# Narrowing the carried-key and inter-tile query work of the chunked linear attention to the tiles that use it

A Trainium2 kernel in raw Bass, reviewed for correctness before it was run.

## The reference

~~~python
import jax, jax.numpy as jnp
from jax import lax
import numpy as np
D_MODEL = 1024
BATCH = 1
SEQ = 512
DEPTH = 1
GLA_HEADS = 4
GLA_QK = D_MODEL // 2
GLA_V = D_MODEL
GLA_DK = GLA_QK // GLA_HEADS
GLA_DV = GLA_V // GLA_HEADS
GLA_LOWRANK = 16
GLA_LOGIT_NORM = 16.0
HGRN_EXPAND = 128
HGRN_HEADS = D_MODEL // HGRN_EXPAND
HGRN_K = D_MODEL
HGRN_V = D_MODEL
HGRN_DV = HGRN_V // HGRN_HEADS
D_FF = ((8 * D_MODEL // 3 + 255) // 256) * 256
CONV_W = 3
CHUNK = 64
EPS = 1e-6
IN_SIZES = (GLA_QK, GLA_QK, GLA_V, GLA_V, GLA_LOWRANK,
            HGRN_K, HGRN_K, HGRN_V, HGRN_V, D_MODEL, D_MODEL)
D_IN = sum(IN_SIZES)
kernel_name = "hybrid_gla_hgrn2_convffn_adaln"
def rmsnorm(x, w):
    x32 = x.astype(jnp.float32)
    return x32 * lax.rsqrt(jnp.mean(x32 * x32, axis=-1, keepdims=True) + EPS) * w.astype(jnp.float32)
def chunk_gated_linear_attn(q, k, v, log_g, scale):
    B, T, H, dk = q.shape
    dv = v.shape[-1]
    N = T // CHUNK
    def blk(t):
        return t.astype(jnp.float32).reshape(B, N, CHUNK, H, t.shape[-1]).transpose(0, 3, 1, 2, 4)
    q, k, v, log_g = blk(q) * scale, blk(k), blk(v), blk(log_g)
    b = jnp.cumsum(log_g, axis=3)
    b_ref = b[..., CHUNK // 2 - 1:CHUNK // 2, :]
    b_last = b[..., -1:, :]
    causal = jnp.tril(jnp.ones((CHUNK, CHUNK), dtype=bool))
    scores = jnp.einsum('bhnik,bhnjk->bhnij', q * jnp.exp(b - b_ref), k * jnp.exp(b_ref - b))
    scores = jnp.where(causal, scores, 0.0)
    o_intra = jnp.einsum('bhnij,bhnjv->bhniv', scores, v)
    chunk_state = jnp.einsum('bhnjk,bhnjv->bhnkv', k * jnp.exp(b_last - b), v)
    chunk_decay = jnp.exp(b_last[..., 0, :])
    def step(S, inp):
        d, u = inp
        return d[..., None] * S + u, S
    _, S_prev = lax.scan(step, jnp.zeros((B, H, dk, dv), jnp.float32),
                         (jnp.moveaxis(chunk_decay, 2, 0), jnp.moveaxis(chunk_state, 2, 0)))
    S_prev = jnp.moveaxis(S_prev, 0, 2)
    o_inter = jnp.einsum('bhnik,bhnkv->bhniv', q * jnp.exp(b), S_prev)
    return (o_intra + o_inter).transpose(0, 2, 3, 1, 4).reshape(B, T, H, dv)
def token_mixer(h, w_in, w_gk2, b_gk2, gla_norm_w, lb, hgrn_norm_w, w_out):
    B, T, _ = h.shape
    proj = h @ w_in
    idx = np.cumsum(np.array(IN_SIZES))[:-1].tolist()
    gq, gk, gv, gg, glr, hq, hf, hi, hg, ma, mb = jnp.split(proj, idx, axis=-1)
    def heads(t, n):
        return t.reshape(B, T, n, t.shape[-1] // n)
    log_alpha = jax.nn.log_sigmoid((glr @ w_gk2 + b_gk2).astype(jnp.float32)) / GLA_LOGIT_NORM
    o_a = chunk_gated_linear_attn(heads(gq, GLA_HEADS), heads(gk, GLA_HEADS), heads(gv, GLA_HEADS),
                                  heads(log_alpha, GLA_HEADS), GLA_DK ** -0.5)
    y_a = (rmsnorm(o_a, gla_norm_w) * jax.nn.silu(heads(gg, GLA_HEADS))).reshape(B, T, GLA_V)
    sf = jax.nn.sigmoid(hf.astype(jnp.float32))
    f = lb + (1.0 - lb) * sf
    key = (1.0 - lb) * jax.nn.sigmoid(-hf.astype(jnp.float32))
    o_b = chunk_gated_linear_attn(heads(jax.nn.silu(hq), HGRN_HEADS), heads(key, HGRN_HEADS),
                                  heads(hi, HGRN_HEADS), heads(jnp.log(f), HGRN_HEADS), HGRN_EXPAND ** -0.5)
    y_b = (rmsnorm(o_b, hgrn_norm_w) * jax.nn.silu(heads(hg, HGRN_HEADS))).reshape(B, T, HGRN_V)
    merged = jax.nn.sigmoid(ma) * y_a + jax.nn.sigmoid(mb) * y_b
    return merged @ w_out
def conv_ffn(h, w_up, conv_w, conv_b, w_down):
    u = h @ w_up
    u = lax.conv_general_dilated(u, conv_w[:, None, :].astype(u.dtype), window_strides=(1,),
                                 padding=[(CONV_W - 1, 0)],
                                 dimension_numbers=('NWC', 'WIO', 'NWC'),
                                 feature_group_count=2 * D_FF) + conv_b
    gate, up = jnp.split(u, 2, axis=-1)
    return (jax.nn.silu(gate) * up) @ w_down
def setup_inputs(seed: int = 0) -> dict:
    key = jax.random.key(seed)
    ks = jax.random.split(key, 20)
    def nrm(k, shape, scale):
        return jax.random.normal(k, shape, jnp.float32) * scale
    return {
        "x": nrm(ks[0], (BATCH, SEQ, D_MODEL), 1.0),
        "c": nrm(ks[1], (BATCH, D_MODEL), 1.0),
        "w_ada": nrm(ks[2], (DEPTH, D_MODEL, 6 * D_MODEL), 0.5 * D_MODEL ** -0.5),
        "b_ada": nrm(ks[3], (DEPTH, 6 * D_MODEL), 0.02),
        "norm_mix_w": 1.0 + nrm(ks[4], (DEPTH, D_MODEL), 0.02),
        "w_in": nrm(ks[5], (DEPTH, D_MODEL, D_IN), D_MODEL ** -0.5),
        "w_gk2": nrm(ks[6], (DEPTH, GLA_LOWRANK, GLA_QK), GLA_LOWRANK ** -0.5),
        "b_gk2": nrm(ks[7], (DEPTH, GLA_QK), 0.1),
        "gla_norm_w": 1.0 + nrm(ks[8], (DEPTH, GLA_DV), 0.02),
        "hgrn_lb": nrm(ks[9], (DEPTH + 1, HGRN_K), 0.1),
        "hgrn_norm_w": 1.0 + nrm(ks[10], (DEPTH, HGRN_DV), 0.02),
        "w_out": nrm(ks[11], (DEPTH, D_MODEL, D_MODEL), D_MODEL ** -0.5),
        "norm_ffn_w": 1.0 + nrm(ks[12], (DEPTH, D_MODEL), 0.02),
        "w_up": nrm(ks[13], (DEPTH, D_MODEL, 2 * D_FF), D_MODEL ** -0.5),
        "conv_w": nrm(ks[14], (DEPTH, CONV_W, 2 * D_FF), CONV_W ** -0.5),
        "conv_b": nrm(ks[15], (DEPTH, 2 * D_FF), 0.02),
        "w_down": nrm(ks[16], (DEPTH, D_FF, D_MODEL), D_FF ** -0.5),
        "final_norm_w": 1.0 + nrm(ks[17], (D_MODEL,), 0.02),
    }
def reference(x, c, w_ada, b_ada, norm_mix_w, w_in, w_gk2, b_gk2, gla_norm_w, hgrn_lb,
              hgrn_norm_w, w_out, norm_ffn_w, w_up, conv_w, conv_b, w_down, final_norm_w):
    out_dtype = x.dtype
    lb_all = jnp.cumsum(jax.nn.softmax(hgrn_lb.astype(jnp.float32), axis=0), axis=0)
    c_act = jax.nn.silu(c.astype(jnp.float32))
    h_res = x
    for l in range(DEPTH):
        ada = c_act @ w_ada[l] + b_ada[l]
        sh_a, sc_a, g_a, sh_f, sc_f, g_f = [t[:, None, :] for t in jnp.split(ada, 6, axis=-1)]
        h = rmsnorm(h_res, norm_mix_w[l]) * (1.0 + sc_a) + sh_a
        h_res = h_res + g_a * token_mixer(h, w_in[l], w_gk2[l], b_gk2[l], gla_norm_w[l],
                                          lb_all[l], hgrn_norm_w[l], w_out[l])
        h = rmsnorm(h_res, norm_ffn_w[l]) * (1.0 + sc_f) + sh_f
        h_res = h_res + g_f * conv_ffn(h, w_up[l], conv_w[l], conv_b[l], w_down[l])
    return rmsnorm(h_res, final_norm_w).astype(out_dtype)
_drawn_inputs = setup_inputs
def setup_inputs(seed=0):
    import zlib
    import numpy as np
    out = dict(_drawn_inputs(seed))
    spreads = {}
    factors = {'b_ada': 2.736,
     'norm_mix_w': 8.0,
     'w_gk2': 2.728,
     'b_gk2': 8.0,
     'gla_norm_w': 27.145,
     'hgrn_lb': 8.0,
     'hgrn_norm_w': 22.985,
     'norm_ffn_w': 22.748,
     'conv_b': 21.99,
     'final_norm_w': 8.503}
    for name, (base, spread) in spreads.items():
        noise = np.random.default_rng([zlib.crc32(name.encode()), seed]).standard_normal(out[name].shape)
        drawn = base * np.exp(spread * noise) if base else spread * noise
        out[name] = __import__('jax').numpy.asarray(drawn.astype(out[name].dtype))
    for name, factor in factors.items():
        out[name] = (out[name] * factor).astype(out[name].dtype)
    return out
~~~

## The kernel before

This version passed the check below.

Parts that the change does not touch are left out, as marked.

~~~python
from contextlib import ExitStack
import concourse.bass as bass
from concourse import mybir
F32 = mybir.dt.float32
F32R = mybir.dt.float32r
BF16 = mybir.dt.bfloat16
U32 = mybir.dt.uint32
ALU = mybir.AluOpType
ACT = mybir.ActivationFunctionType
P = 128
D = 1024
T = 512
KT = D // P
TT = T // P
CHUNK = 64
NCH = T // CHUNK
GROUPS = 4
D_FF = 2816
FT = D_FF // P
GLA_QK, GLA_V, LOWRANK = 512, 1024, 16
GLA_DV = GLA_V // GROUPS
HGRN_DV = 128
LOGIT_NORM = 16.0
SCALE2 = 1.0 / 128
EPS = 1e-6
GQ, GK, GV, GG = 0, GLA_QK, 2 * GLA_QK, 2 * GLA_QK + GLA_V
GLR = GG + GLA_V
HQ = GLR + LOWRANK
HF, HI, HG, MA, MB = (HQ + i * D for i in range(1, 6))
VALUES = [(GV, 256), (GV + P, 256), (HI, 256), (HI + P, 256)]
REST = [(HF, 256), (HF + P, 256), (GG, 256), (GG + P, 256), (MA, 256), (MA + P, 256),
        (HQ, 256), (HQ + P, 256), (HG, 256), (HG + P, 256), (MB, 256), (MB + P, 256)]
UNITS_FIRST = VALUES + [(GQ, P), (GK, P)] + REST
UNITS = [(GQ, P), (GK, P)] + VALUES + REST
NU = len(UNITS)
U_MIX = 0
U_OUT = U_MIX + GROUPS * NU
U_UP = U_OUT + KT
U_DOWN = U_UP + 2 * FT
U_END = U_DOWN + FT
RING, RAW = 6, 3
AHEAD = 4
LAST = 18
S_A, S_HQ, S_B = 8, 12, 14
N_ACT, N_DVE = 16, 10
B_PROJ, B_MISC, B_STATE, B_O = 0, 2, 4, 6
V_BANKS = (0, 1, 4, 5)
OUT_BANKS = (0, 1, 4, 5)
TAKE_AFTER = (0, 1, 3, 5)
MISC_Z = 2
MISC_T = (2, 2, 3)
MISC_S = (3, 3, 2)
O_B = (6, 7, 2, 3)
GROUP_STATES = 3 * (TT - 1)
EARLY = 3 * P
M_LO = (7, 7, 8, 8, 8, 8, 9, 10)
V_BADA, V_NMIX, V_NFFN, V_CONVB, V_LB, V_BGK = 0, 48, 56, 64, 108, 124
V_TAP0, V_TAP1, V_TAP2 = 128, 172, 256
PIECES = KT // 2
SUMS_AFTER = {(0, 0): 1, (1, 2): 2, (3, 2): 3}
TURN_AFTER = {(0, 1): 1, (1, 3): 2, (3, 3): 3}
def slot(u):
    return u % RING
def raw_slot(u):
    return (u - AHEAD) % RAW
def raw_count(u):
    return (u - AHEAD) // RAW + 1
def act_count(n):
    return n + 1 if n < S_HQ else n - 1
def dve_count(n):
    return n - S_A + 1
def freed(n, first):
    m = n - RING
    if first and m < 4:
        return 4
    if m < 0:
        return 0
    for quad in (2, S_A, S_B):
        if quad <= m < quad + 4 and not (first and quad == 2):
            return quad + 4
    return m + 1
ADA_LOADS = {5: (0,), 6: (1,), 8: (2,), 9: (3,), 11: (4, 5), 15: (6,), 16: (7,)}
ADA_LOADS_FIRST = {8: (0,), 9: (1,), 10: (2,), 12: (3,), 14: (4,), 16: (5,), 17: (6,), 18: (7,)}
ADA_ROWS = (1, 2, 4, 5, 7, 8, 11, 15)
ADA_ROWS_FIRST = (5, 6, 7, 8, 11, 12, 13, 15)
HI_AT = {0: (2, 3, 4), 1: (5,), 3: (6,), 4: (7,), 6: (8, 9, 10), 7: (11,), 8: (12,), 9: (13,),
         12: (14, 15, 16), 13: (17,), 14: (18,), 15: (19,)}
HI_AT_FIRST = {1: (5,), 4: (6,), 5: (7, 8), 6: (9, 10), 7: (11,), 8: (12,), 9: (13,),
               12: (14, 15, 16), 13: (17,), 14: (18,), 15: (19,)}
def build(nc, x, c, w_ada, b_ada, norm_mix_w, w_in, w_gk2, b_gk2, gla_norm_w, hgrn_lb, hgrn_norm_w,
          w_out, norm_ffn_w, w_up, conv_w, conv_b, w_down, final_norm_w, out):
    ctx = ExitStack()
    with ctx:
        def sem(name):
            return ctx.enter_context(nc.semaphore(name))
        def sbuf(stack):
            def alloc(name, shape, dt=F32):
                return stack.enter_context(nc.sbuf_tensor(name, shape, dt))
            return alloc
        sb = sbuf(ctx)
        raw = sb("raw", [P, RAW, KT, P])
# ... lines 102 to 148 left out
        ks = sm("ks", [P, 2, T])
        qe = sm("qe", [P, 2, T])
        kp = sm("kp", [P, 2, T])
        bcum = sm("bcum", [P, 2, T])
        d_ref = sm("d_ref", [P, 2, T])
        d_last = sm("d_last", [P, 2, T])
        lg = sm("lg", [P, 2, T])
        key = sm("key", [P, 2, T])
        qry = sm("qry", [P, 2, T])
        decay = sm("decay", [P, 3, NCH])
        kx = sm("kx", [P, 2, TT, CHUNK])
        qx = sm("qx", [P, 2, TT, CHUNK])
        kT = sm("kT", [P, 2, TT, P])
        sT = sm("sT", [P, 2, TT, P])
        state = sm("state", [P, TT - 1, 2 * P])
# ... lines 164 to 182 left out
        gf_dram = nc.dram_tensor("gf_dram", [D], F32, kind="Internal").ap()
        xT_dram = nc.dram_tensor("xT_saved_dram", [P, KT, T], F32, kind="Internal").ap()
        ps = ctx.enter_context(nc.psum_tensor("ps", [P, 8, T], F32))
# ... lines 186 to 242 left out
        d_made = sem("d_made")
        exp_made = sem("exp_made")
        kd_made = sem("kd_made")
        qd_made = sem("qd_made")
        kk_made = sem("kk_made")
        qq_made = sem("qq_made")
        turned = sem("turned")
        kT_made = sem("kT_made")
# ... lines 251 to 290 left out
        fin_step = sem("fin_step")
        fsq_made = sem("fsq_made")
        frs_made = sem("frs_made")
        fin_weighed = sem("fin_weighed")
        fin_made = sem("fin_made")
        fin_last_act = sem("fin_last_act")
        fin_last_dve = sem("fin_last_dve")
        def unit_view(w):
            return w[0].rearrange("(k p) c -> p k c", p=P)
        win_v, wout_v, wup_v, wada_v = map(unit_view, (w_in, w_out, w_up, w_ada))
        wdown_v = w_down[0].rearrange("(f p) n -> f p n", p=P)
        def prod_wait(eng, g, n):
            m, gg = (n - 2, g) if n >= 2 else (n - 2 + NU, g - 1)
            if m < S_A:
                eng.wait_ge(taken_act, gg * N_ACT + act_count(m))
            else:
                eng.wait_ge(taken_dve, gg * N_DVE + dve_count(m))
        def u_of(w, t):
            if w == 0:
                return ps[:, B_STATE + t // 2, (t % 2) * 2 * P:(t % 2 + 1) * 2 * P]
            return ps[:, B_STATE + w - 1, t * P:(t + 1) * P]
        def by_chunk(ap, odd):
            return ap.rearrange("p (t c i) -> p t c i", c=2, i=CHUNK)[:, :, odd]
        def one_per_chunk(h, odd):
            return decay[:, h].rearrange("p (t c) -> p t c", c=2)[:, :, odd:odd + 1].to_broadcast([P, TT, CHUNK])
        block = ctx.enter_context(nc.Block())
        @block.sync
        def _(sp):
            sp.dma_start(c_row[:], c[0].rearrange("(r p) -> r p", p=P)).then_inc(c_in, 16)
            for t in range(TT):
                sp.dma_start(x_tok[:, t], x[0, t * P:(t + 1) * P, :]).then_inc(x_in[t], 16)
            for i in range(PIECES):
                if i >= 2:
                    sp.wait_ge(ada0_summed, i - 1)
                for a in range(2):
                    c0 = a * D + 2 * i * P
                    sp.dma_start(ada_w0[:, i % 2, :, a], wada_v[:, :, c0:c0 + 2 * P]).then_inc(ada0_in[i], 16)
                for a in range(2):
                    c0 = VALUES[2 * a][0]
                    sp.dma_start(w_first[:, 2 * i:2 * i + 2, 2 * a:2 * a + 2],
                                 win_v[:, 2 * i:2 * i + 2, c0:c0 + 2 * P].rearrange("p k (u c) -> p k u c", c=P)
                                 ).then_inc(w_first_in[i], 16)
            def load(u, src, free):
                if free is not None:
                    sp.wait_ge(lo_made, free)
                sp.dma_start(raw[:, raw_slot(u)], src).then_inc(raw_in[raw_slot(u)], 16)
            def ada_loads(g, ms):
                for m in ms:
# ... lines 339 to 344 left out
            def group_loads(g, first):
                for n in range(NU):
# ... lines 347 to 349 left out
                    if first and n == S_A:
                        sp.dma_start(gnw_b[:], gla_norm_w.to_broadcast([P, 2 * P])).then_inc(nw_in, 16)
                        sp.dma_start(hnw_b[:], hgrn_norm_w.to_broadcast([P, P])).then_inc(nw_in, 16)
                    if not (first and n < AHEAD):
                        load(u, win_v[:, :, bass.ds(g * step + c0, P)],
# ... lines 355 to 364 left out
            for j in range(KT):
                load(U_OUT + j, wout_v[:, :, j * P:(j + 1) * P], U_OUT + j - RAW + 1)
                if j == 5:
# ... lines 368 to 371 left out
                    sp.dma_start(hres[:], xT_dram).then_inc(xT_back, 16)
                    sp.dma_start(fw_b[:], final_norm_w.rearrange("(a d) -> a d", a=1).to_broadcast([P, D])
                                 ).then_inc(fw_in, 16)
                if j == 7:
                    sp.wait_ge(gf_saved, 16)
                    sp.dma_start(gf_b[:], gf_dram.rearrange("(a d) -> a d", a=1).to_broadcast([P, D])
                                 ).then_inc(gf_in, 16)
            with sp.Fori(0, 7) as r:
# ... lines 380 to 402 left out
        def _(pool):
# ... lines 404 to 406 left out
            pool.affine_select(out=ident[:], in_=ident[:], compare_op=ALU.not_equal, fill=1.0, base=0,
                               pattern=[[-1, P]], channel_multiplier=1).then_inc(const_made, 1)
            pool.memset(w_lr[:], 0.0).then_inc(w_lr_zero, 1)
            pool.memset(gk2[:], 0.0).then_inc(gk2_zero, 1)
            pool.wait_ge(w_lr_zero, 1)
            pool.dma_start(w_lr[:, :, 0:LOWRANK], win_v[:, :, GLR:GLR + LOWRANK]).then_inc(w_lr_in, 16)
            pool.wait_ge(gk2_zero, 1)
            for j in range(4):
                pool.dma_start(gk2[32 * j:32 * j + LOWRANK, :], w_gk2[0]).then_inc(gk2_in, 16)
            pool.memset(scan_mask[:], 1.0).then_inc(mask_made, 1)
            pool.memset(causal[:], 1.0).then_inc(mask_made, 1)
            pool.wait_ge(mask_made, 2)
            pool.memset(scan_mask[:].rearrange("p (c t) -> p c t", t=CHUNK)[:, :, 0:1], 0.0).then_inc(mask_made, 1)
            pool.affine_select(out=causal[:], in_=causal[:], compare_op=ALU.is_ge, fill=0.0, base=0,
                               pattern=[[1, P]], channel_multiplier=-1).then_inc(mask_made, 1)
            pool.wait_ge(proj_done, 1)
            pool.memset(sT[:], 0.0).then_inc(mask_made, 1)
            def times_q(g, h, q):
                s = h % 2
                pool.wait_ge(exp_made, g * 15 + 5 * h + 4)
                pool.tensor_tensor(qs[:, s], qs[:, s], q, ALU.mult).then_inc(qq_made, 1)
                pool.wait_ge(exp_made, g * 15 + 5 * h + 5)
                pool.tensor_tensor(qx[:, s], by_chunk(qe[:, s], 1), by_chunk(q, 1), ALU.mult).then_inc(qd_made, 1)
                pool.tensor_tensor(by_chunk(qe[:, s], 1), by_chunk(qe[:, s], 1), one_per_chunk(h, 0), ALU.mult
                                   ).then_inc(qd_made, 1)
                pool.wait_ge(qd_made, g * 6 + 2 * h + 2)
                pool.tensor_tensor(qe[:, s], qe[:, s], q, ALU.mult).then_inc(qq_made, 1)
            def gate_mul(g, j):
                n = S_A + j if j < TT else S_B + j - TT
                pool.wait_ge(taken_act, g * N_ACT + act_count(n))
                pool.tensor_tensor(sg[:, j % 2, 0:2 * P], sg[:, j % 2, 0:2 * P], sg[:, j % 2, 2 * P:T], ALU.mult
                                   ).then_inc(sides_made, 1)
                pool.wait_ge(taken_dve, g * N_DVE + dve_count(n))
                pool.wait_ge(sides_made, g * 2 * TT + j + 1)
                pool.tensor_tensor(gate[:, j], gate[:, j], sg[:, j % 2, 0:2 * P], ALU.mult).then_inc(gated, 1)
            def both(g, t):
                pool.wait_ge(y_made, g * 3 * TT + TT + 2 * t + 2)
                pool.tensor_tensor(gate[:, t], gate[:, t], gate[:, TT + t], ALU.add).then_inc(summed, 1)
            def group(g, first):
                pool.wait_ge(taken_act, g * N_ACT + act_count(4 if first else 0))
                times_q(g, 0, qry[:, 1])
                for j in range(TT):
                    gate_mul(g, j)
                pool.wait_ge(taken_dve, g * N_DVE + dve_count(S_HQ))
                times_q(g, 1, qry[:, 0])
                pool.wait_ge(taken_dve, g * N_DVE + dve_count(S_HQ + 1))
                times_q(g, 2, qry[:, 1])
                for j in range(TT, 2 * TT - 1):
                    gate_mul(g, j)
                for t in range(TT - 1):
# ... lines 457 to 472 left out
        def _(act):
            def split_hi(u, count, free):
# ... lines 475 to 477 left out
                act.activation(w_hi[:, slot(u)].rearrange("p k c -> p (k c)"),
                               raw[:, raw_slot(u)].rearrange("p k c -> p (k c)"), ACT.Copy).then_inc(hi_made, 1)
            def split_hi_g(g, n):
                u = U_MIX + n
# ... lines 482 to 500 left out
            for t in range(TT):
# ... lines 502 to 506 left out
                if t:
                    act.wait_ge(x_turned, 2 * t - 1)
                    act.activation(xT[:, 0:4, (t - 1) * P:t * P], ps[:, 2 + (2 * t - 2) % 4].rearrange("p (k c) -> p k c", c=P),
                                   ACT.Copy).then_inc(xT_made_act, 1)
            act.wait_ge(start_dve, 3)
            act.activation(rst[:, :], rst[:, :], ACT.Sqrt).then_inc(start_act, 1)
            act.wait_ge(x_turned, 2 * TT - 1)
            act.activation(xT[:, 0:4, (TT - 1) * P:], ps[:, 4].rearrange("p (k c) -> p k c", c=P),
                           ACT.Copy).then_inc(xT_made_act, 1)
            act.wait_ge(rb_done, 1)
            act.activation(rb[:], ps[:, 6], ACT.Copy).then_inc(rb_made, 1)
            def ada0_take(i):
                act.wait_ge(ada0_summed, i + 1)
                act.wait_ge(ada0_turned, i)
                act.activation(ada_row[:], ps[:, 7, 0:P], ACT.Copy).then_inc(ada0_row_made, 1)
            def first_hi(i):
                act.wait_ge(w_first_in[i], 32)
                act.activation(w_hi[:, 0:4, 2 * i:2 * i + 2].rearrange("p u k c -> p k u c"),
                               w_first[:, 2 * i:2 * i + 2], ACT.Copy).then_inc(hi_made, 1)
            ada0_take(0)
            first_hi(0)
            for k in range(KT):
                act.wait_ge(xs_made, k + 1)
                act.activation(h_hi[:, k], xs[:, k % 2], ACT.Identity, bias=ada[:, k:k + 1]).then_inc(h_hi_made, 1)
                act.activation(h_full[:, k], xs[:, k % 2], ACT.Identity, bias=ada[:, k:k + 1]
                               ).then_inc(h_full_made, 1)
                if k in (1, 3, 5):
                    ada0_take(k // 2 + 1)
                    first_hi(k // 2 + 1)
            split_hi(U_MIX + AHEAD, 16 * raw_count(U_MIX + AHEAD), None)
            act.wait_ge(start_dve, 6)
            act.activation(lbt[:, 1:3].rearrange("p a k -> p (a k)"), lbt[:, 1:3].rearrange("p a k -> p (a k)"),
                           ACT.Exp).then_inc(start_act, 1)
            act.wait_ge(lr_done, 1)
            act.activation(lrT[:, :], ps[:, B_MISC], ACT.Copy).then_inc(lr_taken, 1)
            def exps(g, h, inv):
                s = h % 2
                act.wait_ge(d_made, g * 6 + 2 * h + 2)
                if h == 2:
                    act.wait_ge(o_done, g * 3 + 1)
                else:
                    act.wait_ge(o_done, g * 3)
                act.activation(kp[:, s], d_last[:, s], ACT.Exp, scale=-inv).then_inc(exp_made, 1)
                act.activation(decay[:, h], bcum[:, s, CHUNK - 1::CHUNK], ACT.Exp, scale=inv).then_inc(exp_made, 1)
                act.activation(ks[:, s], d_ref[:, s], ACT.Exp, scale=-inv).then_inc(exp_made, 1)
                act.activation(qs[:, s], d_ref[:, s], ACT.Exp, scale=inv).then_inc(exp_made, 1)
                act.activation(qe[:, s], bcum[:, s], ACT.Exp, scale=inv).then_inc(exp_made, 1)
            def softplus(g):
                act.wait_ge(z_made, g + 1)
                act.activation(lg[:, 1], lg[:, 0], ACT.Abs).then_inc(soft_step, 1)
                act.wait_ge(soft_step, g * 3 + 1)
                act.activation(lg[:, 1], lg[:, 1], ACT.Exp, scale=-1.0).then_inc(soft_step, 1)
                act.wait_ge(soft_step, g * 3 + 2)
                act.activation(lg[:, 1], lg[:, 1], ACT.Ln, bias=one_c).then_inc(soft_step, 1)
            def take_kT(g, h):
                act.wait_ge(turned, g * 3 + h + 1)
                act.wait_ge(u_done, g * 3 + (1 if h == 2 else 0))
                act.activation(kT[:, h % 2].rearrange("p t c -> p (t c)"), ps[:, MISC_T[h]], ACT.Copy
                               ).then_inc(kT_made, 1)
            def gla_rms(g):
                act.wait_ge(o_done, g * 3 + 1)
                for t in range(TT):
                    act.wait_ge(sq_made, g * 12 + max(t - 1, 0))
                    act.activation(squares[:, (t % 2) * 2 * P:(t % 2 + 1) * 2 * P],
                                   ps[:, B_O + t // 2, (t % 2) * 2 * P:(t % 2 + 1) * 2 * P], ACT.Square,
                                   accum_out=rms[:, t:t + 1]).then_inc(sq_made, 1)
                root(g, 0, 0, TT, GLA_DV)
            def hgrn_rms(g):
                for i in range(2 * TT):
                    w, t = i // TT, i % TT
                    if t == 0:
                        act.wait_ge(o_done, g * 3 + 2 + w)
                    act.wait_ge(sq_made, g * 12 + TT + max(i - 3, 0))
                    act.activation(squares[:, (i % 4) * P:(i % 4 + 1) * P], ps[:, O_B[t], w * P:(w + 1) * P],
                                   ACT.Square, accum_out=rms[:, TT + i:TT + i + 1]).then_inc(sq_made, 1)
                root(g, 1, TT, 3 * TT, HGRN_DV)
                act.activation(cols[:, 62:63], one_c, ACT.Sigmoid)
            def root(g, i, a, b, dv):
                act.wait_ge(sq_made, g * 12 + b)
                act.wait_ge(y_made, g * 12)
                act.activation(rn[:, a:b], rms[:, a:b], ACT.Ln, bias=eps_c, scale=SCALE2 / dv).then_inc(rms_made, 1)
                act.wait_ge(rms_made, g * 2 + i + 1)
                act.activation(rn[:, a:b], rn[:, a:b], ACT.Exp, scale=-0.5).then_inc(rn_made, 1)
            def take_merged(g):
                act.wait_ge(xT_out, 16)
                act.wait_ge(mt_done, g * TT + TT)
                for i in range(2):
                    act.activation(merged[:, bass.ds(g * 2 + i, 1), :].rearrange("p a t -> p (a t)"),
                                   ps[:, B_STATE + i], ACT.Copy).then_inc(merged_made, 1)
            def merged_hi_early():
                act.wait_ge(merged_made, 6)
                act.wait_ge(proj_done, U_OUT - 1)
                for k in range(6):
                    act.activation(h_hi[:, k, 0:EARLY], merged[:, k, 0:EARLY], ACT.Copy).then_inc(m_hi_made, 1)
            def merged_hi_late(a, b):
                act.wait_ge(proj_done, U_OUT)
                act.activation(h_hi[:, a:b, EARLY:T], merged[:, a:b, EARLY:T], ACT.Copy).then_inc(m_hi_made, 1)
            def group(g, first, last):
                v0 = 0 if first else 2
                q0 = 4 if first else 0
                for n in range(NU):
# ... lines 608 to 611 left out
                    if n == 8:
                        for i in range(2):
                            act.wait_ge(sig_made, g * 4 + i + 1)
                            act.activation(lg[:, i], lg[:, i], ACT.Ln, bias=lb[:, bass.ds(g * 2 + i, 1)],
                                           scale=omlb[:, bass.ds(g * 2 + i, 1)]).then_inc(ln_made, 1)
                        take_kT(g, 0)
                    if n == 10:
# ... lines 619 to 636 left out
                    if v0 <= n < v0 + 4:
                        act.activation(v[:, n - v0], bank, ACT.Copy).then_inc(taken_act, 1)
                    elif n == q0:
                        act.wait_ge(qq_made, g * 6)
                        act.activation(qry[:, 1], bank, ACT.Copy).then_inc(taken_act, 1)
                    elif n == q0 + 1:
                        act.wait_ge(kk_made, g * 6)
                        act.activation(key[:, 1], bank, ACT.Copy).then_inc(taken_act, 1)
                    elif n in (6, 7):
                        i = n - 6
# ... lines 647 to 649 left out
                        else:
                            act.wait_ge(kk_made, g * 6 + 2)
                        act.activation(lg[:, i], bank, ACT.Sigmoid).then_inc(sig_made, 1)
                        act.activation(key[:, i], bank, ACT.Sigmoid, scale=-1.0).then_inc(taken_act, 1)
                    elif S_HQ <= n < S_B:
                        act.wait_ge(qq_made, g * 6 + 2)
                        act.activation(qry[:, n - S_HQ], bank, ACT.Sigmoid).then_inc(sig_made, 1)
                    else:
# ... lines 658 to 673 left out
            for k in (6, 7):
                act.activation(h_hi[:, k], ps[:, B_STATE + k - 6], ACT.Copy).then_inc(m_hi_made, 1)
            split_hi(U_OUT + 4, 16 * raw_count(U_OUT + 4), U_OUT)
            split_hi(U_OUT + 5, 16 * raw_count(U_OUT + 5), U_OUT)
            act.activation(cols[:, 62:63], one_c, ACT.Ln).then_inc(start_act, 1)
            for j in range(KT):
# ... lines 680 to 683 left out
                act.wait_ge(a_ffn_made, 1)
                act.activation(prod[:, KT + j], hres[:, j], ACT.Copy, scale=a_ffn[:, j:j + 1]).then_inc(ha_made, 1)
                if 1 <= j < KT - 1:
                    split_u(U_OUT + j + 5)
            act.wait_ge(ss2_done, 1)
            act.activation(rn2[:], ps[:, B_MISC], ACT.Ln, bias=eps_c, scale=1.0 / D).then_inc(rn2_step, 1)
            act.wait_ge(rn2_step, 1)
            act.activation(rn2[:], rn2[:], ACT.Exp, scale=-0.5).then_inc(rn2_step, 1)
            for k in range(KT):
                act.wait_ge(n_made, k + 1)
# ... lines 694 to 697 left out
            def conv_unit(r, m):
# ... lines 699 to 703 left out
                act.activation(conv[:, m], ps[:, m], ACT.Identity, bias=vecs[:, bass.ds(ch + V_CONVB, 1)],
                               scale=vecs[:, bass.ds(ch + V_TAP2, 1)]).then_inc(conv_a, 1)
            def silu_unit(r, m):
                act.wait_ge(conv_made, r * 6 + m + 1)
# ... lines 708 to 718 left out
            def prod_hi(r, f, free, dst=None):
                act.wait_ge(prod_made, r * 6 + f + 1)
                act.wait_ge(proj_done, free)
                act.activation(dst if dst is not None else h_hi[:, f % 6], prod[:, bass.ds(r * 6 + f, 1), :].rearrange("p a t -> p (a t)"),
                               ACT.Copy).then_inc(p_hi_made, 1)
            act.wait_ge(prod_made, 19)
            for m in range(2):
# ... lines 726 to 731 left out
                act.activation(conv[:, m], ps[:, m], ACT.Identity, bias=vecs[:, V_CONVB + ch:V_CONVB + ch + 1],
                               scale=vecs[:, V_TAP2 + ch:V_TAP2 + ch + 1]).then_inc(conv_a, 1)
            act.wait_ge(conv_made, 43)
            act.activation(conv[:, 0], conv[:, 0], ACT.Silu).then_inc(gate_made, 1)
# ... lines 736 to 743 left out
            for t in range(TT):
# ... lines 745 to 748 left out
                act.wait_ge(frs_made, 2 * t + 2)
                act.activation(frs[:, t:t + 1], frs[:, t:t + 1], ACT.Sqrt, scale=float(D)).then_inc(fsq_made, 1)
                act.wait_ge(fsq_made, 3 * t + 3)
                if t < TT - 1:
                    act.wait_ge(fin_weighed, 2 * t + 2)
                    weighed = prod[:, 4 + 2 * t:6 + 2 * t].rearrange("p a b -> p (a b)")
                    act.activation(weighed, weighed, ACT.Copy, scale=frs[:, t:t + 1]
                                   ).then_inc(fin_made, 1)
                else:
                    act.wait_ge(fin_weighed, 2 * t + 1)
                    act.activation(prod[:, 4 + 2 * t], prod[:, 4 + 2 * t], ACT.Copy, scale=frs[:, t:t + 1]
                                   ).then_inc(fin_last_act, 1)
        @block.vector
        def _(dve):
# ... lines 763 to 774 left out
            dve.wait_ge(start_dve, 1)
            dve.tensor_copy(c_rep[:], c_act.unsqueeze(2).to_broadcast([P, KT, 32])).then_inc(c_rep_made, 1)
            def ada0_finish(i):
                k0 = 2 * i
                def part(ap):
                    return ap.rearrange("p (a b) -> p a b", b=KT)[:, :, k0:k0 + 2]
                dve.wait_ge(ada0_turned, i + 1)
                dve.tensor_tensor(part(ada[:, 0:16]),
# ... lines 783 to 851 left out
            dve.wait_ge(gk2_in, 4 * 16)
            def decays(g, h, b):
                b3 = bcum[:, b].rearrange("p (c t) -> p c t", t=CHUNK)
                if h:
                    dve.wait_ge(ln_made, g * 2 + h)
                dve.wait_ge(exp_made, g * 15 + (0, 0, 5)[h])
                src = lg[:, max(h - 1, 0)]
                dve.tensor_tensor_scan(bcum[:, b], scan_mask[:], src, 0.0, ALU.mult, ALU.add).then_inc(scan_made, 1)
                dve.wait_ge(scan_made, g * 3 + h + 1)
                for dst, at in ((d_last, CHUNK - 1), (d_ref, CHUNK // 2 - 1)):
                    dve.tensor_tensor(dst[:, b].rearrange("p (c t) -> p c t", t=CHUNK), b3,
                                      b3[:, :, at:at + 1].to_broadcast([P, NCH, CHUNK]),
                                      ALU.subtract).then_inc(d_made, 1)
            def times_k(g, h):
                s = h % 2
                def with_key(dst, e, view):
                    if h == 0:
                        return dve.tensor_tensor(dst, e, view(key[:, 1]), ALU.mult)
                    return dve.scalar_tensor_tensor(out=dst, in0=view(key[:, h - 1]),
                                                    scalar=omlb[:, bass.ds(g * 2 + (h - 1), 1)], in1=e,
                                                    op0=ALU.mult, op1=ALU.mult)
                def first_half(ap):
                    return by_chunk(ap, 0)
                def whole(ap):
                    return ap
                dve.wait_ge(exp_made, g * 15 + 5 * h + 2)
                d = decay[:, h].rearrange("p (t c) -> p t c", c=2)
                with_key(kx[:, s], first_half(kp[:, s]), first_half).then_inc(kd_made, 1)
                dve.tensor_tensor(decay2[:, h], d[:, :, 0], d[:, :, 1], ALU.mult).then_inc(kd_made, 1)
                dve.tensor_tensor(first_half(kp[:, s]), first_half(kp[:, s]), one_per_chunk(h, 1), ALU.mult
                                  ).then_inc(kd_made, 1)
                dve.wait_ge(kd_made, g * 9 + 3 * h + 3)
                with_key(kp[:, s], kp[:, s], whole).then_inc(kk_made, 1)
                dve.wait_ge(exp_made, g * 15 + 5 * h + 3)
                with_key(ks[:, s], ks[:, s], whole).then_inc(kk_made, 1)
            def mask_scores(g, h):
                dve.wait_ge(scored, g * 3 + h + 1)
                dve.wait_ge(o_done, g * 3 + (1 if h == 2 else 0))
                dve.wait_ge(sT_made, g * 3 + h)
                dve.memset(cols[:, 63:64], 0.0)
                dve.copy_predicated(sT[:, h % 2], causal[:].bitcast(U32).unsqueeze(1).to_broadcast([P, TT, P]),
                                    ps[:, MISC_S[h]].rearrange("p (t i) -> p t i", i=P)).then_inc(sT_made, 1)
            def states(g, w):
                dve.wait_ge(o_done, g * 3 + (1 if w else 0))
                dv = 2 * P if w == 0 else P
                side = slice((w == 2) * P, (w == 2) * P + dv)
                for t in range(TT - 1):
                    if t == 0:
                        dve.wait_ge(u_done, g * 3 + w + 1)
                        ins = dve.tensor_copy(state[:, 0, side], u_of(w, 0))
                    else:
                        dve.wait_ge(state_made, g * GROUP_STATES + (TT - 1) * w + t)
                        ins = dve.scalar_tensor_tensor(out=state[:, t, side], in0=state[:, t - 1, side],
                                                       scalar=decay2[:, w, t:t + 1], in1=u_of(w, t),
                                                       op0=ALU.mult, op1=ALU.add)
                    ins.then_inc(state_made, 1)
# ... lines 908 to 911 left out
            def weigh(g, n):
# ... lines 913 to 917 left out
                else:
                    dve.wait_ge(summed, g * TT)
                    ins = dve.tensor_tensor(gate[:, TT + n - S_B].rearrange("p (a b) -> p a b", b=P),
                                            bank.rearrange("p (a b) -> p a b", b=P),
                                            hnw_b[:].unsqueeze(1).to_broadcast([P, 2, P]), ALU.mult)
                ins.then_inc(taken_dve, 1)
            def gla_y(g, t):
# ... lines 925 to 1137 left out
        def _(pe):
            def three(dst, pairs, start=True, stop=True):
                n = len(pairs)
                for i, ((a_hi, a_lo), (b_hi, b_lo)) in enumerate(pairs):
                    pe.matmul(dst, a_hi, b_hi, start=start and i == 0, stop=False)
                    pe.matmul(dst, a_hi, b_lo, start=False, stop=False)
                    last = pe.matmul(dst, a_lo, b_hi, start=False, stop=stop and i == n - 1)
                return last
            def unit(u, bank):
                s = slot(u)
                return three(ps[:, bank], [((w_hi[:, s, k], w_lo[:, s, k]), (h_hi[:, k], h_lo[:, k]))
                                           for k in range(KT)])
            pe.wait_ge(const_made, 3)
# ... lines 1151 to 1187 left out
            def low_rank_part(half):
                for k in range(4 * half, 4 * half + 4):
                    pe.wait_ge(h_full_made, k + 1)
                    j = 32 * (k % 4)
                    last = pe.matmul(ps[j:j + 32, B_MISC], w_lr[:, k], h_full[:, k], start=half == 0, stop=half == 1)
                return last
            pe.wait_ge(vecs_made, 3)
            pe.wait_ge(xT_made_act, KT // 2)
            pe.wait_ge(w_lr_in, 16)
            for k in range(KT):
                pe.wait_ge(lo_made, k // 2 + 1)
                pe.wait_ge(h_lo_made, k + 1)
                for t in range(TT):
                    if k == KT - 1 and t == 0:
                        low_rank_part(0)
                        low_rank_part(1).then_inc(lr_done, 1)
                    tok = slice(t * P, (t + 1) * P)
                    last = three(ps[:, V_BANKS[t]].rearrange("p (a b) -> p a b", b=P),
                                 [((h_hi[:, k, tok], h_lo[:, k, tok]), (w_hi[:, 0:4, k], w_lo[:, 0:4, k]))],
                                 start=k == 0, stop=k == KT - 1)
                    if k == KT - 1:
                        last.then_inc(proj_done, 1)
                    if (k, t) in SUMS_AFTER:
                        ada0_sums(SUMS_AFTER[k, t])
                    if (k, t) in TURN_AFTER:
                        ada0_turn(TURN_AFTER[k, t])
            def turn(g, h):
                pe.wait_ge(kk_made, g * 6 + 2 * h + 1)
                for t in range(TT):
                    last = pe.transpose(ps[:, MISC_T[h], t * P:(t + 1) * P], kp[:, h % 2, t * P:(t + 1) * P], ident[:])
                last.then_inc(turned, 1)
            def score(g, h):
                pe.wait_ge(kk_made, g * 6 + 2 * h + 2)
                pe.wait_ge(qq_made, g * 6 + 2 * h + 1)
                pe.wait_ge(qd_made, g * 6 + 2 * h + 1)
                half = CHUNK // 2
                for t in range(TT):
                    for j in range(0, P, half):
                        i = slice(t * P + j, t * P + (j // CHUNK + 1) * CHUNK)
                        last = pe.matmul(ps[j:j + half, MISC_S[h], i], ks[:, h % 2, t * P + j:t * P + j + half],
                                         qs[:, h % 2, i], start=True, stop=True)
                    for j in range(0, CHUNK, half):
                        last = pe.matmul(ps[j:j + half, MISC_S[h], t * P + CHUNK:(t + 1) * P],
                                         kx[:, h % 2, t, j:j + half], qx[:, h % 2, t], start=True, stop=True)
                last.then_inc(scored, 1)
            def tile_states(g, ws):
                pe.wait_ge(kT_made, g * 3 + ws[-1] + 1)
                pe.wait_ge(state_made, g * GROUP_STATES + (TT - 1) * ws[0])
                if ws[0] == 0:
                    pe.wait_ge(merged_made, g * 2)
                for w in ws:
                    dv = slice(0, 2 * P) if w == 0 else slice((w + 1) * P, (w + 2) * P)
                    for t in range(TT - 1):
                        last = pe.matmul(u_of(w, t), kT[:, w % 2, t], v[:, t, dv], start=True, stop=True)
                    last.then_inc(u_done, 1)
            def outputs(g, hs):
                h = hs[-1]
                pe.wait_ge(sT_made, g * 3 + h + 1)
                pe.wait_ge(qq_made, g * 6 + 2 * h + 2)
                pe.wait_ge(state_made, g * GROUP_STATES + (TT - 1) * (h + 1))
                pe.wait_ge(y_made, g * 12 + (TT if h else 0))
                for h in hs:
                    for t in range(TT):
# ... lines 1251 to 1257 left out
                        if t:
                            last = pe.matmul(o, qe[:, h % 2, t * P:(t + 1) * P], state[:, t - 1, side],
                                             start=False, stop=True)
                last.then_inc(o_done, len(hs))
# ... lines 1262 to 1373 left out
            def up_unit(r, m, b):
                pe.wait_ge(lo_made, r * 6 + U_UP + b + 1)
                return unit(U_UP + m, m)
            pe.wait_ge(rn2_step, 1)
            interleaved(U_UP, range(4), n_lo_made, range(1, KT + 1), lambda k: token_major(1 + k // 2))
# ... lines 1379 to 1388 left out
            def down(a_hi, a_lo, u, t, half, start=False, stop=False):
                s = slot(u)
                tok = slice(t * P, (t + 1) * P)
                cols_ = slice(4 * half, 4 * half + 4)
                return three(ps[:, 2 * t + half].rearrange("p (a b) -> p a b", b=P),
                             [((a_hi[:, tok], a_lo[:, tok]),
                               (w_hi[:, s, cols_], w_lo[:, s, cols_]))], start=start, stop=stop)
# ... lines 1396 to 1424 left out
_INS = ["x", "c", "w_ada", "b_ada", "norm_mix_w", "w_in", "w_gk2", "b_gk2", "gla_norm_w", "hgrn_lb",
        "hgrn_norm_w", "w_out", "norm_ffn_w", "w_up", "conv_w", "conv_b", "w_down", "final_norm_w"]
def kernel(**inputs):
# ... lines 1428 to 1432 left out
    for name in _INS:
        a = np.ascontiguousarray(inputs[name])
        arrays[f"in_{name}_dram"] = a
        args.append(nc.dram_tensor(f"in_{name}_dram", a.shape, mybir.dt.from_np(a.dtype), kind="ExternalInput").ap())
    out = nc.dram_tensor("out_dram", (1, T, D), F32, kind="ExternalOutput").ap()
    build(nc, *args, out)
    r = run(nc, [arrays], core_ids=[0])
    return r.results[0]["out_dram"]
~~~

## The change

The recurrent state is carried only out of the first three 128-token tiles and used only by the last three. The change therefore skips the exponentials, decay multiplies, key and query products, transposes and PSUM copy for the parts of `kp`, `qe` and `kT` that no matmul consumes. The last tile keeps the first half of `kp` and the first tile keeps the second half of `qe`, because the cross-chunk scores inside a tile still need them. Semaphore counts stay as they were, so the schedule between engines is unchanged.

~~~diff
--- before.py
+++ after.py
@@ -51,8 +51,9 @@
 MISC_T = (2, 2, 3)
 MISC_S = (3, 3, 2)
 O_B = (6, 7, 2, 3)
 GROUP_STATES = 3 * (TT - 1)
+CARRIED = (TT - 1) * P
 EARLY = 3 * P
 M_LO = (7, 7, 8, 8, 8, 8, 9, 10)
 V_BADA, V_NMIX, V_NFFN, V_CONVB, V_LB, V_BGK = 0, 48, 56, 64, 108, 124
 V_TAP0, V_TAP1, V_TAP2 = 128, 172, 256
@@ -310,10 +311,11 @@
                 return ps[:, B_STATE + t // 2, (t % 2) * 2 * P:(t % 2 + 1) * 2 * P]
             return ps[:, B_STATE + w - 1, t * P:(t + 1) * P]
         def by_chunk(ap, odd):
             return ap.rearrange("p (t c i) -> p t c i", c=2, i=CHUNK)[:, :, odd]
-        def one_per_chunk(h, odd):
-            return decay[:, h].rearrange("p (t c) -> p t c", c=2)[:, :, odd:odd + 1].to_broadcast([P, TT, CHUNK])
+        def one_per_tile(h, odd, t0):
+            d = decay[:, h].rearrange("p (t c) -> p t c", c=2)
+            return d[:, t0:t0 + TT - 1, odd:odd + 1].to_broadcast([P, TT - 1, CHUNK])
         block = ctx.enter_context(nc.Block())
         @block.sync
         def _(sp):
             sp.dma_start(c_row[:], c[0].rearrange("(r p) -> r p", p=P)).then_inc(c_in, 16)
@@ -426,12 +428,12 @@
                 pool.wait_ge(exp_made, g * 15 + 5 * h + 4)
                 pool.tensor_tensor(qs[:, s], qs[:, s], q, ALU.mult).then_inc(qq_made, 1)
                 pool.wait_ge(exp_made, g * 15 + 5 * h + 5)
                 pool.tensor_tensor(qx[:, s], by_chunk(qe[:, s], 1), by_chunk(q, 1), ALU.mult).then_inc(qd_made, 1)
-                pool.tensor_tensor(by_chunk(qe[:, s], 1), by_chunk(qe[:, s], 1), one_per_chunk(h, 0), ALU.mult
-                                   ).then_inc(qd_made, 1)
+                second = by_chunk(qe[:, s], 1)[:, 1:TT]
+                pool.tensor_tensor(second, second, one_per_tile(h, 0, 1), ALU.mult).then_inc(qd_made, 1)
                 pool.wait_ge(qd_made, g * 6 + 2 * h + 2)
-                pool.tensor_tensor(qe[:, s], qe[:, s], q, ALU.mult).then_inc(qq_made, 1)
+                pool.tensor_tensor(qe[:, s, P:T], qe[:, s, P:T], q[:, P:T], ALU.mult).then_inc(qq_made, 1)
             def gate_mul(g, j):
                 n = S_A + j if j < TT else S_B + j - TT
                 pool.wait_ge(taken_act, g * N_ACT + act_count(n))
                 pool.tensor_tensor(sg[:, j % 2, 0:2 * P], sg[:, j % 2, 0:2 * P], sg[:, j % 2, 2 * P:T], ALU.mult
@@ -545,13 +547,13 @@
                 if h == 2:
                     act.wait_ge(o_done, g * 3 + 1)
                 else:
                     act.wait_ge(o_done, g * 3)
-                act.activation(kp[:, s], d_last[:, s], ACT.Exp, scale=-inv).then_inc(exp_made, 1)
+                act.activation(kp[:, s, 0:CARRIED + CHUNK], d_last[:, s, 0:CARRIED + CHUNK], ACT.Exp, scale=-inv).then_inc(exp_made, 1)
                 act.activation(decay[:, h], bcum[:, s, CHUNK - 1::CHUNK], ACT.Exp, scale=inv).then_inc(exp_made, 1)
                 act.activation(ks[:, s], d_ref[:, s], ACT.Exp, scale=-inv).then_inc(exp_made, 1)
                 act.activation(qs[:, s], d_ref[:, s], ACT.Exp, scale=inv).then_inc(exp_made, 1)
-                act.activation(qe[:, s], bcum[:, s], ACT.Exp, scale=inv).then_inc(exp_made, 1)
+                act.activation(qe[:, s, CHUNK:T], bcum[:, s, CHUNK:T], ACT.Exp, scale=inv).then_inc(exp_made, 1)
             def softplus(g):
                 act.wait_ge(z_made, g + 1)
                 act.activation(lg[:, 1], lg[:, 0], ACT.Abs).then_inc(soft_step, 1)
                 act.wait_ge(soft_step, g * 3 + 1)
@@ -560,9 +562,9 @@
                 act.activation(lg[:, 1], lg[:, 1], ACT.Ln, bias=one_c).then_inc(soft_step, 1)
             def take_kT(g, h):
                 act.wait_ge(turned, g * 3 + h + 1)
                 act.wait_ge(u_done, g * 3 + (1 if h == 2 else 0))
-                act.activation(kT[:, h % 2].rearrange("p t c -> p (t c)"), ps[:, MISC_T[h]], ACT.Copy
+                act.activation(kT[:, h % 2, 0:TT - 1].rearrange("p t c -> p (t c)"), ps[:, MISC_T[h], 0:CARRIED], ACT.Copy
                                ).then_inc(kT_made, 1)
             def gla_rms(g):
                 act.wait_ge(o_done, g * 3 + 1)
                 for t in range(TT):
@@ -871,18 +873,20 @@
                                                     scalar=omlb[:, bass.ds(g * 2 + (h - 1), 1)], in1=e,
                                                     op0=ALU.mult, op1=ALU.mult)
                 def first_half(ap):
                     return by_chunk(ap, 0)
+                def carried(ap):
+                    return ap[:, 0:CARRIED]
                 def whole(ap):
                     return ap
                 dve.wait_ge(exp_made, g * 15 + 5 * h + 2)
                 d = decay[:, h].rearrange("p (t c) -> p t c", c=2)
                 with_key(kx[:, s], first_half(kp[:, s]), first_half).then_inc(kd_made, 1)
                 dve.tensor_tensor(decay2[:, h], d[:, :, 0], d[:, :, 1], ALU.mult).then_inc(kd_made, 1)
-                dve.tensor_tensor(first_half(kp[:, s]), first_half(kp[:, s]), one_per_chunk(h, 1), ALU.mult
-                                  ).then_inc(kd_made, 1)
+                first = first_half(kp[:, s])[:, 0:TT - 1]
+                dve.tensor_tensor(first, first, one_per_tile(h, 1, 0), ALU.mult).then_inc(kd_made, 1)
                 dve.wait_ge(kd_made, g * 9 + 3 * h + 3)
-                with_key(kp[:, s], kp[:, s], whole).then_inc(kk_made, 1)
+                with_key(kp[:, s, 0:CARRIED], kp[:, s, 0:CARRIED], carried).then_inc(kk_made, 1)
                 dve.wait_ge(exp_made, g * 15 + 5 * h + 3)
                 with_key(ks[:, s], ks[:, s], whole).then_inc(kk_made, 1)
             def mask_scores(g, h):
                 dve.wait_ge(scored, g * 3 + h + 1)
@@ -1212,9 +1216,9 @@
                     if (k, t) in TURN_AFTER:
                         ada0_turn(TURN_AFTER[k, t])
             def turn(g, h):
                 pe.wait_ge(kk_made, g * 6 + 2 * h + 1)
-                for t in range(TT):
+                for t in range(TT - 1):
                     last = pe.transpose(ps[:, MISC_T[h], t * P:(t + 1) * P], kp[:, h % 2, t * P:(t + 1) * P], ident[:])
                 last.then_inc(turned, 1)
             def score(g, h):
                 pe.wait_ge(kk_made, g * 6 + 2 * h + 2)
~~~

## The check

The check is the build for the chip, then a run in the instruction-level simulator with its race detector on. The run must end, and the outputs must be finite and agree with the reference within bounds. The ways it can end:

A. it passes
B. a data race: two accesses to the same memory (SBUF, PSUM or DRAM) that nothing orders, a PSUM bank conflict among them
C. a semaphore race: a wait that different increments can meet, or an increment or clear that is not ordered with a wait and can change what the wait sees
D. deadlock or hang: instructions wait on each other for ever, whether the build finds the cycle, the simulator stops, or the run times out
E. NaN or inf turns up in an output or on the way
F. wrong values: finite, but they differ from the reference by more than the check allows
G. a read of memory that was never written or still holds another tile's data, or an access out of bounds
H. the build refuses the kernel: no space, an operand or instruction that the hardware rules do not allow, or a check of the builder such as low-precision accumulation
I. the chip stops the program with an error

## The review, before the run

The risk is that a trimmed range is still read somewhere. Second is a lost increment, third is stale PSUM that used to be overwritten.

**`kp`.** ScalarE now writes columns 0:448 (`CARRIED + CHUNK` = 384 + 64).
- `kx` reads `first_half(kp[:, s])`, which is 0:64, 128:192, 256:320 and 384:448. All of it is written.
- The decay multiply takes `[:, 0:TT - 1]` of that view, so tiles 0–2. `one_per_tile(h, 1, 0)` gives the second-chunk decay of tiles 0–2, shape [P, 3, 64] on both sides.
- `with_key(kp[:, s, 0:CARRIED], ..., carried)` covers 0:384, and `carried` slices the key to the same 384 columns, for both the `tensor_tensor` and `scalar_tensor_tensor` forms.
- `turn` transposes tiles 0–2, which are exactly those columns. Columns 448:512 are never written and have no visible reader.

**`kT`.** `take_kT` copies PSUM columns 0:384 into `kT[:, h % 2, 0:TT - 1]`, 384 elements on both sides. `tile_states` reads `kT[:, w % 2, t]` for `t in range(TT - 1)`, so tile 3 was dead before.

**`qe`.** ScalarE writes 64:512.
- `qx` reads the odd chunks 64:128, 192:256, 320:384 and 448:512, all written.
- `second` is tiles 1–3 of that view, and `one_per_tile(h, 0, 1)` takes first-chunk decays of tiles 1–3, so the tile offsets match.
- The final product covers 128:512 with `q[:, P:T]`.
- `outputs` uses `qe` only under `if t:`, so tile 0 is never a stationary operand. `qx` for tile 0 is made from the raw exponential, as before.

**Counts per group.** `exp_made` 5 per h (15), `kd_made` 3 (9), `kk_made` 2 (6), `qd_made` 2 (6), `qq_made` 2 (6), `turned` 1 and `kT_made` 1. Each instruction that carried an increment still carries it; `turn` increments on its last transpose, now t = 2. No wait changes meaning and no cycle is added.

**Reuse in flight.** The happens-before edges are the same and nearly all accesses are subsets of the old ones. Two reads lost the overwrite that followed them in SBUF.
- `kx` reading `kp[384:448]` is covered by the VectorE wait `kd_made >= g * 9 + 3 * h + 3` before `kk_made`. That reaches `o_done` through `turn`, `kT`, the states and `outputs`, and `exps` waits on `o_done` before rewriting the slot.
- `qx` reading `qe[64:128]` is covered by the Pool wait on `qd_made` before the last `qq_made`, which `outputs` awaits.

**Least trusted place: PSUM columns 384:512 of banks 2 and 3.** `mask_scores` reads the whole bank `MISC_S[h]`, including cells above the causal boundary that the score matmuls never write.
- Transposes used to refill all 512 columns; now the last 128 keep older values.
- Bank 2 was filled by the low-rank product, and `MISC_Z` puts the gate product there; bank 3 took part in the initial x transposes and holds earlier scores. These are finite values, not NaN.
- They come from earlier PE writes, so the wait on `scored` orders them before the read.
- The causal mask in `copy_predicated` discards them, leaving the zeros of `sT`.
- As the Trainium skill's PSUM page states, a starting matmul clears bits and not data. The old version already read such cells after `start=True` scores.

**Build rules.** The slices are plain unit-step or two-level patterns with equal shapes. `one_per_chunk` has no remaining use in the shown code, and both known callers were converted. A use in the omitted lines would be a name error, but nothing suggests one.

**Numerics.** Every consumed element goes through the same operations in the same order, so the output should be unchanged.

Chances: A 95%, B 1%, C 0.3%, D 0.4%, E 0.8%, F 0.8%, G 1%, H 0.5%, I 0.2%.

Forecast: A.

## The result

The version failed with a data race.

~~~text
RaceCondition: Single-core race (core 0)
WRITE(qe) without proper synchronization with prior op READ(qe) which is Pool instruction #22, but this WRITE is only synchronized with Pool instructions through #20.
Prior Instruction I-539 :  PL TensorTensor wait:S[exp_made]>=5 out=[dt.float32@qx_set:[[512, 128], [1, 256]]] in=[dt.float32@qe_set+64:[[1024, 128], [128, 4], [1, 64]], dt.float32@qry_set+576:[[1024, 128], [128, 4], [1, 64]]] op=AluOpType.mult  update:S[qd_made]++1
Current Instruction I-540 :  PL TensorTensor out=[dt.float32@qe_set+192:[[1024, 128], [128, 3], [1, 64]]] in=[dt.float32@qe_set+192:[[1024, 128], [128, 3], [1, 64]], dt.float32@decay_set+2:[[24, 128], [2, 3], [0, 64]]] op=AluOpType.mult  update:S[qd_made]++1
~~~

## The repair

A later version passed the same check. Against the failing version:

~~~diff
--- before.py
+++ after.py
@@ -423,18 +423,19 @@
                                pattern=[[1, P]], channel_multiplier=-1).then_inc(mask_made, 1)
             pool.wait_ge(proj_done, 1)
             pool.memset(sT[:], 0.0).then_inc(mask_made, 1)
             def times_q(g, h, q):
                 s = h % 2
                 pool.wait_ge(exp_made, g * 15 + 5 * h + 4)
                 pool.tensor_tensor(qs[:, s], qs[:, s], q, ALU.mult).then_inc(qq_made, 1)
                 pool.wait_ge(exp_made, g * 15 + 5 * h + 5)
                 pool.tensor_tensor(qx[:, s], by_chunk(qe[:, s], 1), by_chunk(q, 1), ALU.mult).then_inc(qd_made, 1)
+                pool.wait_ge(qd_made, g * 6 + 2 * h + 1)
                 second = by_chunk(qe[:, s], 1)[:, 1:TT]
                 pool.tensor_tensor(second, second, one_per_tile(h, 0, 1), ALU.mult).then_inc(qd_made, 1)
                 pool.wait_ge(qd_made, g * 6 + 2 * h + 2)
                 pool.tensor_tensor(qe[:, s, P:T], qe[:, s, P:T], q[:, P:T], ALU.mult).then_inc(qq_made, 1)
             def gate_mul(g, j):
                 n = S_A + j if j < TT else S_B + j - TT
                 pool.wait_ge(taken_act, g * N_ACT + act_count(n))
                 pool.tensor_tensor(sg[:, j % 2, 0:2 * P], sg[:, j % 2, 0:2 * P], sg[:, j % 2, 2 * P:T], ALU.mult
                                    ).then_inc(sides_made, 1)
@@ -876,18 +877,19 @@
                     return by_chunk(ap, 0)
                 def carried(ap):
                     return ap[:, 0:CARRIED]
                 def whole(ap):
                     return ap
                 dve.wait_ge(exp_made, g * 15 + 5 * h + 2)
                 d = decay[:, h].rearrange("p (t c) -> p t c", c=2)
                 with_key(kx[:, s], first_half(kp[:, s]), first_half).then_inc(kd_made, 1)
                 dve.tensor_tensor(decay2[:, h], d[:, :, 0], d[:, :, 1], ALU.mult).then_inc(kd_made, 1)
+                dve.wait_ge(kd_made, g * 9 + 3 * h + 1)
                 first = first_half(kp[:, s])[:, 0:TT - 1]
                 dve.tensor_tensor(first, first, one_per_tile(h, 1, 0), ALU.mult).then_inc(kd_made, 1)
                 dve.wait_ge(kd_made, g * 9 + 3 * h + 3)
                 with_key(kp[:, s, 0:CARRIED], kp[:, s, 0:CARRIED], carried).then_inc(kk_made, 1)
                 dve.wait_ge(exp_made, g * 15 + 5 * h + 3)
                 with_key(ks[:, s], ks[:, s], whole).then_inc(kk_made, 1)
             def mask_scores(g, h):
                 dve.wait_ge(scored, g * 3 + h + 1)
                 dve.wait_ge(o_done, g * 3 + (1 if h == 2 else 0))
~~~

## Which parts matter

Each of these was run through the same check:

- only the part of the repair at lines 432 to 432 (from `second = by_chunk(qe[:, s], 1)[:, 1:TT]`) of the failing version: failed with a data race ("RaceCondition: Single-core race (core 0) / WRITE(kp) without proper synchronization with prior op READ(kp) which is DVE instruction #69, but this WRITE is only synchronized with DVE instructions through #66. / Prior Instruction I-2294 : DVE TensorTensor wait:S[exp_made]>=2 out=[dt.float32@kx_set:[[512, 128], [1, 256]]] in=[dt.float32@kp_set:[[1024, 128], [128, 4], [1, 64]], dt.float32@key_set+512:[[1024, 128], [128, 4], [1, 64]]] op=AluOpType.mult  update:S[kd_made]++1")
- only the part of the repair at lines 885 to 885 (from `first = first_half(kp[:, s])[:, 0:TT - 1]`) of the failing version: failed with a data race, as before

## Why

The fault is a write-after-read pair on one engine with no wait between the two instructions. It occurs in two places of the same form.

**The reported pair, on Pool.** In `times_q` the first instruction reads the second half of all four tiles of `qe`: `pool.tensor_tensor(qx[:, s], by_chunk(qe[:, s], 1), by_chunk(q, 1), ALU.mult)`. The next one overwrites the second half of tiles 1 to 3: `pool.tensor_tensor(second, second, one_per_tile(h, 0, 1), ALU.mult)`.

The message matches these lines. The wait `exp_made>=5` is `g * 15 + 5 * h + 5` with g = 0 and h = 0. I-539 reads `qe_set+64` as `[128, 4], [1, 64]`. I-540 writes `qe_set+192` as `[128, 3], [1, 64]`, and 192 is 128 + 64, the second half of tile 1. The 192 columns it writes are all columns that I-539 reads.

No semaphore wait orders them. The wait on `exp_made`, which ScalarE raises, stands before the read and says nothing of it. The wait `pool.wait_ge(qd_made, g * 6 + 2 * h + 2)` stands after the write. Hence the read is Pool instruction #22 and the write is synchronized only through #20.

**Why the version before passed.** It had no wait there either. Its write was `by_chunk(qe[:, s], 1)`, the very pattern the `qx` product reads. The check accepted that pair. After the change the write covers three of the four blocks, and the check no longer accepts it.

**The second pair, on VectorE.** In `times_k`, `with_key(kx[:, s], first_half(kp[:, s]), first_half)` reads four blocks of `kp`. Then `dve.tensor_tensor(first, first, one_per_tile(h, 1, 0), ALU.mult)` writes three of them. The `decay2` product between them does not touch `kp`, and the wait for `kd_made` at `+ 3` comes after the write. Here the write starts where the read starts, so a shifted start is not needed for the complaint.

**The repair.** `pool.wait_ge(qd_made, g * 6 + 2 * h + 1)` holds the write until the `qx` product has completed. Pool raises `qd_made` twice per h and six times per group, so the count above its start value by 2h + 1 is that product. `dve.wait_ge(kd_made, g * 9 + 3 * h + 1)` does the same for the `kx` product, the first of three increments per h. It is placed after the `decay2` product is issued.

The runs of parts show that both are needed. With the Pool wait alone the race moves to `kp`. With the VectorE wait alone the run fails with a data race as before. Each wait adds a real ordering edge on completion and is not a mere relabelling.

**What has nothing to do with it.** The narrowed exponentials, the last `qe` and `kp` products, the shorter `turn` and the shorter `kT` copy all remain in the repaired version, which passes. Restoring the two full-width decay multiplies should also bring back the accepted pattern (not run).

**Not settled.** The runs show that identical patterns pass in both places and that the two narrower writes fail. They do not show whether the check requires equal patterns, equal regions, or a write that covers the whole read.

## On a chip

Harm on a chip is not shown. The Trainium skill's GPSIMD reference says a core starts the next instruction once it has finished its share of the last, and both Pool instructions use the same partitions, which suggests the Pool read is over before the write. For the VectorE pair, the skill's VectorE page measures stale data only for a same-engine read after a write, so nothing shown settles a write after a read.

## The review in hindsight

The step that went wrong is "The happens-before edges are the same and nearly all accesses are subsets of the old ones." It assumed that shrinking an access cannot create a race. That follows where each old overlapping pair was ordered by an edge, and these two pairs had no semaphore edge: they passed with no wait between read and write, on identical patterns.

The review then looked at "Two reads lost the overwrite that followed them", the columns `kp[384:448]` and `qe[64:128]`. It found waits for those and left the columns that are still overwritten unexamined. The waits it cites, `kd_made >= g * 9 + 3 * h + 3` and the Pool wait on `qd_made` at `+ 2`, both stand after the decay multiplies and cannot order those writes.

The missing waits could be seen before any run, though the version before had passed without them. No `wait_ge` lies between the `qx` product and `second`, or between the `kx` product and `first`. The neighbouring in-place steps do wait on their own engine: the `qd_made` wait before the final `qe` product, the `kd_made` wait before the final `kp` product, and the `soft_step` waits in `softplus`. Those guard reads after writes, and they show that elsewhere this kernel adds a wait between dependent steps on one engine, which made the two pairs without one worth a question.

The range, count and stale-PSUM arguments were sound, and the passing repair keeps the trimmed ranges.

## What to carry to other kernels

When an in-place operation is narrowed, list each earlier reader of that buffer on the same engine and find the wait between the read and the write. A pair that passed with no wait while both patterns were identical can be refused once the write covers only part of the read, even from the same start address. A wait placed after the write does not order it. When one such pair turns up, look for its twin on other engines, since repairing one here only uncovered the other.
